# First-block attention output: the high-part rounding of the gated heads moves from the Scalar engine to GpSimd, with the waits and a-gate prefetch rearranged to match

A Trainium2 kernel in raw Bass, reviewed for correctness before it was run.

## The reference

~~~python
import jax, jax.numpy as jnp
from jax import lax
import numpy as np
import math
D_MODEL = 1024
BATCH = 1
SEQ = 1024
DEPTH = 1
N_META = 16
GRID_W = 64
HEAD_DIM = 64
N_Q_HEADS = 8
N_KV_HEADS = 2
GQA_GROUP = N_Q_HEADS // N_KV_HEADS
ATTN_WIDTH = N_Q_HEADS * HEAD_DIM
KV_WIDTH = N_KV_HEADS * HEAD_DIM
FOURIER_GROUPS = 8
FOURIER_GROUP_DIM = 64
FOURIER_WIDTH = FOURIER_GROUPS * FOURIER_GROUP_DIM
MIX_WIDTH = FOURIER_WIDTH + ATTN_WIDTH
IN_WIDTH = 2 * FOURIER_WIDTH + ATTN_WIDTH + 2 * KV_WIDTH + ATTN_WIDTH
SPLIT_POINTS = (FOURIER_WIDTH, 2 * FOURIER_WIDTH, 2 * FOURIER_WIDTH + ATTN_WIDTH,
                2 * FOURIER_WIDTH + ATTN_WIDTH + KV_WIDTH,
                2 * FOURIER_WIDTH + ATTN_WIDTH + 2 * KV_WIDTH)
Q_BLOCK = 128
ROPE_THETA = 10000.0
AXIS_ROT_DIM = HEAD_DIM // 2
AXIS_N_FREQ = AXIS_ROT_DIM // 2
EPS = 1e-6
def rmsnorm(x, g):
    xf = x.astype(jnp.float32)
    y = xf * lax.rsqrt(jnp.mean(xf * xf, axis=-1, keepdims=True) + EPS)
    return (y * g.astype(jnp.float32)).astype(x.dtype)
def axial_rope_tables(n_tok):
    rows = n_tok // GRID_W
    j = jnp.arange(n_tok, dtype=jnp.int32)
    row = (j // GRID_W - rows // 2).astype(jnp.float32)
    col = (j % GRID_W - GRID_W // 2).astype(jnp.float32)
    freqs = 1.0 / (ROPE_THETA ** (jnp.arange(AXIS_N_FREQ, dtype=jnp.float32) * 2.0 / AXIS_ROT_DIM))
    ang = jnp.concatenate([row[:, None] * freqs, col[:, None] * freqs], axis=-1)
    ang = jnp.concatenate([jnp.zeros((N_META, HEAD_DIM // 2), jnp.float32), ang], axis=0)
    return jnp.cos(ang), jnp.sin(ang)
def apply_rope(x, cos, sin):
    b, h, l, d = x.shape
    xf = x.astype(jnp.float32).reshape(b, h, l, d // 2, 2)
    x0, x1 = xf[..., 0], xf[..., 1]
    out = jnp.stack([x0 * cos - x1 * sin, x0 * sin + x1 * cos], axis=-1)
    return out.reshape(b, h, l, d).astype(x.dtype)
def gqa_block(q_blk, k, v):
    s = jnp.einsum('bkgqd,bksd->bkgqs', q_blk, k).astype(jnp.float32) * (HEAD_DIM ** -0.5)
    p = jax.nn.softmax(s, axis=-1)
    return jnp.einsum('bkgqs,bksd->bkgqd', p.astype(v.dtype), v)
def fourier_branch(f_in, w_fmix, b_fmix):
    b, l, _ = f_in.shape
    f = f_in.reshape(b, l, FOURIER_GROUPS, FOURIER_GROUP_DIM).astype(jnp.float32)
    fr = jnp.real(jnp.fft.fftn(f, axes=(1, 3), norm='ortho')).astype(f_in.dtype)
    out = jnp.einsum('blgc,gcd->blgd', fr, w_fmix) + b_fmix
    return out.reshape(b, l, FOURIER_WIDTH)
def attention_branch(q, k, v, q_g, k_g, cos, sin, n_tok):
    b, l, _ = q.shape
    q = q.reshape(b, l, N_Q_HEADS, HEAD_DIM).transpose(0, 2, 1, 3)
    k = k.reshape(b, l, N_KV_HEADS, HEAD_DIM).transpose(0, 2, 1, 3)
    v = v.reshape(b, l, N_KV_HEADS, HEAD_DIM).transpose(0, 2, 1, 3)
    q = apply_rope(rmsnorm(q, q_g), cos, sin)
    k = apply_rope(rmsnorm(k, k_g), cos, sin)
    q = q.reshape(b, N_KV_HEADS, GQA_GROUP, l, HEAD_DIM)
    out_meta = gqa_block(q[:, :, :, :N_META], k, v)
    n_blk = n_tok // Q_BLOCK
    q_real = q[:, :, :, N_META:].reshape(b, N_KV_HEADS, GQA_GROUP, n_blk, Q_BLOCK, HEAD_DIM)
    q_real = q_real.transpose(3, 0, 1, 2, 4, 5)
    out_real = lax.map(lambda qb: gqa_block(qb, k, v), q_real)
    out_real = out_real.transpose(1, 2, 3, 0, 4, 5).reshape(b, N_KV_HEADS, GQA_GROUP, n_tok, HEAD_DIM)
    out = jnp.concatenate([out_meta, out_real], axis=3).reshape(b, N_Q_HEADS, l, HEAD_DIM)
    return out.transpose(0, 2, 1, 3).reshape(b, l, ATTN_WIDTH)
def first_inputs(seed: int = 0) -> dict:
    key = jax.random.key(seed)
    ks = jax.random.split(key, 10)
    f32 = jnp.float32
    x = jax.random.normal(ks[0], (BATCH, SEQ, D_MODEL), f32)
    meta_tokens = jax.random.normal(ks[1], (N_META, D_MODEL), f32)
    norm_g = 1.0 + 0.05 * jax.random.normal(ks[2], (DEPTH, D_MODEL), f32)
    w_in = jax.random.normal(ks[3], (DEPTH, D_MODEL, IN_WIDTH), f32) * D_MODEL ** -0.5
    w_fmix = jax.random.normal(ks[4], (DEPTH, FOURIER_GROUPS, FOURIER_GROUP_DIM, FOURIER_GROUP_DIM), f32) * FOURIER_GROUP_DIM ** -0.5
    b_fmix = 0.02 * jax.random.normal(ks[5], (DEPTH, FOURIER_GROUPS, FOURIER_GROUP_DIM), f32)
    q_norm_g = 1.0 + 0.05 * jax.random.normal(ks[6], (DEPTH, HEAD_DIM), f32)
    k_norm_g = 1.0 + 0.05 * jax.random.normal(ks[7], (DEPTH, HEAD_DIM), f32)
    w_out = jax.random.normal(ks[8], (DEPTH, MIX_WIDTH, D_MODEL), f32) * MIX_WIDTH ** -0.5
    final_g = 1.0 + 0.05 * jax.random.normal(ks[9], (D_MODEL,), f32)
    return {"x": x, "meta_tokens": meta_tokens, "norm_g": norm_g, "w_in": w_in,
            "w_fmix": w_fmix, "b_fmix": b_fmix, "q_norm_g": q_norm_g, "k_norm_g": k_norm_g,
            "w_out": w_out, "final_g": final_g}
def first_block(x, meta_tokens, norm_g, w_in, w_fmix, b_fmix, q_norm_g, k_norm_g, w_out, final_g):
    b, n_tok, d = x.shape
    cos, sin = axial_rope_tables(n_tok)
    meta = jnp.broadcast_to(meta_tokens.astype(x.dtype)[None], (b, N_META, d))
    h = jnp.concatenate([meta, x], axis=1)
    for i in range(DEPTH):
        u = rmsnorm(h, norm_g[i])
        proj = jnp.einsum('bld,de->ble', u, w_in[i])
        f_in, f_gate, q, k, v, a_gate = jnp.split(proj, SPLIT_POINTS, axis=-1)
        f_out = fourier_branch(f_in, w_fmix[i], b_fmix[i]) * jax.nn.silu(f_gate)
        a_out = attention_branch(q, k, v, q_norm_g[i], k_norm_g[i], cos, sin, n_tok) * jax.nn.silu(a_gate)
        mixed = jnp.concatenate([f_out, a_out], axis=-1)
        h = h + jnp.einsum('ble,ed->bld', mixed, w_out[i])
    h = rmsnorm(h, final_g)
    return h[:, N_META:]
ATT_HEADS = 8
ATT_WIDTH = ATT_HEADS * HEAD_DIM
CONV_GROUPS = 8
CONV_WIDTH = D_MODEL - ATT_WIDTH
CONV_K = 3
FFN_CONV_K = 3
D_FF = 2816
RMS_EPS = 1e-6
IN_COLS = 3 * ATT_WIDTH + 3 * CONV_WIDTH + 2 * D_MODEL
IN_SPLITS = (ATT_WIDTH, 2 * ATT_WIDTH, 3 * ATT_WIDTH,
             3 * ATT_WIDTH + CONV_WIDTH, 3 * ATT_WIDTH + 2 * CONV_WIDTH,
             3 * ATT_WIDTH + 3 * CONV_WIDTH, 3 * ATT_WIDTH + 3 * CONV_WIDTH + D_MODEL)
def rms_norm(x, g):
    xf = x.astype(jnp.float32)
    var = jnp.mean(xf * xf, axis=-1, keepdims=True)
    return (xf * lax.rsqrt(var + RMS_EPS) * g.astype(jnp.float32)).astype(x.dtype)
def causal_dwconv(u, w):
    kw = w.shape[0]
    s = u.shape[1]
    up = jnp.pad(u, ((0, 0), (kw - 1, 0), (0, 0)))
    y = up[:, 0:s, :] * w[0]
    for i in range(1, kw):
        y = y + up[:, i:i + s, :] * w[i]
    return y
def stick_breaking_attention(q, k, v):
    _, _, s, dh = q.shape
    scale = 1.0 / math.sqrt(dh)
    outs = []
    for blk in range(s // Q_BLOCK):
        t0 = blk * Q_BLOCK
        t1 = t0 + Q_BLOCK
        qb = q[:, :, t0:t1]
        kb = k[:, :, :t1]
        vb = v[:, :, :t1]
        z = jnp.einsum("bhqd,bhkd->bhqk", qb, kb).astype(jnp.float32) * scale
        t_idx = t0 + jnp.arange(Q_BLOCK)[:, None]
        s_idx = jnp.arange(t1)[None, :]
        strict = s_idx < t_idx
        log_keep = jnp.where(strict, jax.nn.log_sigmoid(-z), 0.0)
        later = lax.cumsum(log_keep, axis=3, reverse=True) - log_keep
        w = jnp.where(strict, jnp.exp(jax.nn.log_sigmoid(z) + later), 0.0)
        outs.append(jnp.einsum("bhqk,bhkd->bhqd", w, vb.astype(jnp.float32)))
    return jnp.concatenate(outs, axis=2).astype(q.dtype)
def second_inputs(seed: int = 0) -> dict:
    key = jax.random.key(seed)
    ks = jax.random.split(key, 14)
    f32 = jnp.float32
    def nrm(k, shape, fan_in):
        return jax.random.normal(k, shape, f32) * (fan_in ** -0.5)
    def gain(k):
        return 1.0 + 0.05 * jax.random.normal(k, (DEPTH, D_MODEL), f32)
    return {
        "x": jax.random.normal(ks[0], (BATCH, SEQ, D_MODEL), f32),
        "norm_mix_pre": gain(ks[1]),
        "w_in": nrm(ks[2], (DEPTH, D_MODEL, IN_COLS), D_MODEL),
        "conv_mix_w": nrm(ks[3], (DEPTH, CONV_K, CONV_WIDTH), CONV_K),
        "w_att_branch": nrm(ks[4], (DEPTH, ATT_WIDTH, D_MODEL), ATT_WIDTH),
        "w_conv_branch": nrm(ks[5], (DEPTH, CONV_WIDTH, D_MODEL), CONV_WIDTH),
        "w_out": nrm(ks[6], (DEPTH, D_MODEL, D_MODEL), D_MODEL),
        "norm_mix_post": gain(ks[7]),
        "norm_ffn_pre": gain(ks[8]),
        "w_up": nrm(ks[9], (DEPTH, D_MODEL, 2 * D_FF), D_MODEL),
        "conv_ffn_w": nrm(ks[10], (DEPTH, FFN_CONV_K, 2 * D_FF), FFN_CONV_K),
        "w_down": nrm(ks[11], (DEPTH, D_FF, D_MODEL), D_FF),
        "norm_ffn_post": gain(ks[12]),
    }
def second_block(x, norm_mix_pre, w_in, conv_mix_w, w_att_branch, w_conv_branch, w_out,
              norm_mix_post, norm_ffn_pre, w_up, conv_ffn_w, w_down, norm_ffn_post):
    b, s, _ = x.shape
    for l in range(DEPTH):
        h = rms_norm(x, norm_mix_pre[l])
        proj = h @ w_in[l]
        q, k, v, cb, cc, cx, g_att, g_conv = jnp.split(proj, IN_SPLITS, axis=-1)
        def heads(t):
            return t.reshape(b, s, ATT_HEADS, HEAD_DIM).transpose(0, 2, 1, 3)
        o = stick_breaking_attention(heads(q), heads(k), heads(v))
        y_att = o.transpose(0, 2, 1, 3).reshape(b, s, ATT_WIDTH) @ w_att_branch[l]
        y_conv = (cb * causal_dwconv(cc * cx, conv_mix_w[l])) @ w_conv_branch[l]
        merged = jax.nn.sigmoid(g_att) * y_att + jax.nn.sigmoid(g_conv) * y_conv
        x = x + rms_norm(merged @ w_out[l], norm_mix_post[l])
        h = rms_norm(x, norm_ffn_pre[l])
        u = causal_dwconv(h @ w_up[l], conv_ffn_w[l])
        a, g = jnp.split(u, 2, axis=-1)
        f = (jax.nn.gelu(g, approximate=True) * a) @ w_down[l]
        x = x + rms_norm(f, norm_ffn_post[l])
    return x
def setup_inputs(seed=0):
    out = dict(first_inputs(seed))
    for name, value in second_inputs(seed + 1).items():
        if name != "x":
            out[name + "_2"] = value
    return out
def reference(
    x, meta_tokens, norm_g, w_in, w_fmix, b_fmix, q_norm_g, k_norm_g, w_out, final_g,
    norm_mix_pre_2, w_in_2, conv_mix_w_2, w_att_branch_2, w_conv_branch_2, w_out_2,
    norm_mix_post_2, norm_ffn_pre_2, w_up_2, conv_ffn_w_2, w_down_2, norm_ffn_post_2,
):
    x = first_block(
        x, meta_tokens, norm_g, w_in, w_fmix, b_fmix, q_norm_g, k_norm_g, w_out, final_g,
    )
    return second_block(
        x, norm_mix_pre_2, w_in_2, conv_mix_w_2, w_att_branch_2, w_conv_branch_2, w_out_2,
        norm_mix_post_2, norm_ffn_pre_2, w_up_2, conv_ffn_w_2, w_down_2, norm_ffn_post_2,
    )
_drawn_inputs = setup_inputs
def setup_inputs(seed=0):
    import zlib
    import numpy as np
    out = dict(_drawn_inputs(seed))
    spreads = {}
    factors = {'b_fmix': 4.271, 'q_norm_g': 8.0, 'k_norm_g': 8.0}
    for name, (base, spread) in spreads.items():
        noise = np.random.default_rng([zlib.crc32(name.encode()), seed]).standard_normal(out[name].shape)
        drawn = base * np.exp(spread * noise) if base else spread * noise
        out[name] = __import__('jax').numpy.asarray(drawn.astype(out[name].dtype))
    for name, factor in factors.items():
        out[name] = (out[name] * factor).astype(out[name].dtype)
    return out
~~~

## The kernel before

This version passed the check below.

Parts that the change does not touch are left out, as marked.

~~~python
from contextlib import ExitStack
import concourse.bass as bass
import numpy as np
from concourse import mybir
F32 = mybir.dt.float32
F32R = mybir.dt.float32r
ALU = mybir.AluOpType
ACT = mybir.ActivationFunctionType
AX = mybir.AxisListType.X
P = 128
D = 1024
KT = D // P
N_TOK = 1024
TT = N_TOK // P
META = 16
POS = N_TOK + META
EPS = 1e-6
DH = 64
HEADS = 8
KV_HEADS = 2
GROUP = HEADS // KV_HEADS
FW = 512
FOLD = POS // 2
FOLDS = 521
REST = FOLDS - 4 * P
REST_HI = 32
REST_LO = 64
REST_ROWS = 80
HALF = FOLD // 2
SLOT = 4 * HALF
WCH = 1024
KEYS = 1044
KPART = KEYS // 3
KTILES = 9
FF = 2816
FT = FF // P
PAIR = 2 * P
PAIRS = HEADS * TT // 2
NEG = -2.0 ** 100
LAG = 3
META_VLO = 32
META_LO = 64
META_ROWS = 80
MIX_ORDER = (4, 5, 0, 1, 2, 3, 6, 7)
VROWS = FT * 2 + 4 + 4
EXP_AND_LN = 6
F_GATE_PAIRS = (1, 2, 3, 1)
A_GATE_PAIRS = (2, 3, 2, 3)
GATE1 = 1792
STEPS = HEADS * TT
GATES = [(kind, f) for f in range(KT) for kind in ("ga", "gc")]
CONVS = [[(kind, f) for kind in ("cc", "cx", "cb")] for f in range(4)]
BESIDE = (CONVS[0][1:2] + GATES[0:1] + CONVS[0][2:] + GATES[1:3] + CONVS[1][:1]
# ... lines 54 to 56 left out
SEGMENTS = (6, 6, 7, 8)
UNIT = 2 * KT * 3
HALF_UNIT = UNIT // 2
COVER = 20
AHEAD = 3 * UNIT + COVER
LAST = 20
C_FIN = 0
C_DFT = C_FIN + 4
C_KV = C_DFT + 4
C_FGATE = C_KV + 2
C_Q = C_FGATE + 4
C_AGATE = C_Q + 4
C_OUT = C_AGATE + 4
C_V2 = C_OUT + 8
C_MIX = C_V2 + 4
C_BR = C_MIX + 9 + len(BESIDE)
C_OUT2 = C_BR + KT
C_UP = C_OUT2 + 8
C_DOWN = C_UP + 2 * FT
C_END = C_DOWN + 2 * FT
ORDER = list(range(C_OUT2 + 4)) + [C_UP, C_UP + 1] + list(range(C_OUT2 + 4, C_UP))
def turn_of(c):
    return ORDER.index(c) if c < C_UP + 2 else c
T_DFT = 0
T_KV = T_DFT + 32
T_Q = T_KV + KTILES
T_OUT = T_Q + TT
T_V2 = T_OUT + 2 * TT
T_OUT2 = T_V2 + TT
U_FGATE = 0
U_AGATE = 4
U_UP = 8
FIRST = [(TT,)] + [(t, t + 1) for t in range(0, TT, 2)]
FIRST_TILES = [t for group in FIRST for t in group]
FIN = [(0, 0), (1, 0), (2, 0), (0, 1), (1, 1), (2, 1), (3, 0), (3, 1)] + [(f, c) for c in (2, 3) for f in range(4)]
FIN_TILES = {2: (2, 3), 4: (4,), 5: (5,), 6: (6,), 7: (7,)}
# ... lines 93 to 131 left out
BORDERS = [2 * TT * s - 2 for s in range(1, 4)]
MIX = mix_units()
SLICES = mix_slices()
# ... lines 135 to 143 left out
DONE = beside_done()
# ... lines 145 to 155 left out
PASSES = conv_passes()
# ... lines 157 to 171 left out
DOWN_LOOPS = (FT - 6) // 4
SEMS = """
# ... lines 174 to 178 left out
pr_sq pr_rope pr_t pr_hi pr_done kv_khh kv_kll kv_vhi vv_meta kdup
sc_half sc_mm sc_max sc_exp pt_mm pt_zero pt_hi pt_lo pt_meta av_mm ag_in0 ag_in1 o_inv o_bank o_out o_hi o_lo
mf_in mf_hi mf_done op_in0 op_in1 gains_in x1_out x1_stored
causal_in causal_set st_a st_v z_mm z_l z_e z_w wt_mm wt_hi wt_lo av2_mm at_hi at_out ones_set vh_hi vh_set
# ... lines 183 to 187 left out
def two_block_kernel(nc, a, const, scratch, out):
    ctx = ExitStack()
    with ctx:
        S = {name: ctx.enter_context(nc.semaphore(name)) for name in SEMS}
        TM = tm_signals()
# ... lines 193 to 197 left out
        TOP = (nc.sbuf_top - base) // 4
        WS = at("w_staging", [P, 2, SLOT], 0)
        WR = at("w_ring", [P, 4, 2, SLOT], 2 * SLOT, F32R)
        c0 = 10 * SLOT
        IDENT = at("ident", [P, P], c0)
        VEC = at("vectors", [P, 3, VROWS], c0 + 128)
        SS = at("sumsq", [P, 16], c0 + 288)
        LN = at("ln", [P, 16], c0 + 304)
        YY = at("rsqrt_guess", [P, 16], c0 + 320)
        MM = at("mean", [P, 16], c0 + 336)
        YA = at("newton_a", [P, 16], c0 + 352)
        YB = at("newton_b", [P, 16], c0 + 368)
        RSTD = at("rstd", [P, 16], c0 + 384)
        RX = at("rstd_x", [P, 16], c0 + 400)
        ZERO = at("zero", [P, 8], c0 + 688)
        NB = at("minus_max", [P, 6], c0 + 424)
        IDR = at("ident_r", [P, P], c0 + 432, F32R)
        CAUSAL = at("causal", [P, P], c0 + 560, F32R)
        c1 = c0 + 696
        ROPE = at("rope", [P, 4, KTILES, DH], c1)
# ... lines 218 to 221 left out
        XN = {}
# ... lines 223 to 226 left out
        GB = at("gain", [P, D], R2 + 12288)
        GROW = at("gain_rows", [KT, P], c1)
        GCOL = at("gain_columns", [P, KT], c1 + P)
        XALL = at("x_tiles", [P, KTILES, D], R2)
        FC = at("f_in", [P, 2, 2, 4, FW], R2, F32R)
        FCT = at("f_in_rest", [P, 2, FW], R2 + 8192, F32R)
        TAILR = at("dft_tail_raw", [P, 4, HALF], R2 + 9216)
        DE = at("dft", [P, 2, 2, 4, HALF], R2 + 9216, F32R)
        ROPER = at("rope_raw", [P, 2, KTILES, DH], R2 + 11296)
        GAINS = at("qk_gains", [P, 2, DH], R2 + 12448)
        FSUM = at("fold_sum", [P, 2, 2, FOLDS], R2 + 11296)
        TAIL = at("dft_tail", [P, 4, HALF], R2 + 13384, F32R)
        FRAW = at("f_in_t", [P, 4, POS], R2 + 14424)
        VROW = at("vector_rows", [VROWS, 3, P], R2 + 18584)
        JUNK0 = at("junk0", [P, D], R2 + 20224)
        CWRAW = at("channel_raw", [P, 2, P], R2 + 19456)
        WBD = at("w_fmix_blocks", [P, 4, P], R2 + 19712)
        CW = at("channel_w", [P, 2, 2, 4, P], R2 + 20224, F32R)
        CHA = at("channel_a", [P, 2, HALF], R1 + 16640)
        FT1 = at("f_out", [P, 4, N_TOK], R2 + 15824)
        A1 = at("u", [P, 2, KT, POS], R1, F32R)
        KSQ = at("k_square", [P, 2, FW], R2)
        KYN = at("k_normed", [P, FW], R2 + 1024)
        KYC = at("k_times_cos", [P, FW], R2 + 1536)
        KYS = at("k_times_sin", [P, FW], R2 + 2048)
        KRQ = at("k_rotated", [P, 2, FW], R2 + 2560)
        GE = at("gate_e", [P, 2, N_TOK], R2 + 3584)
        KV = at("k_v", [P, KTILES, PAIR], R2 + 5632)
        QS = at("q_stack", [P, HEADS, N_TOK], R2, F32R)
        KHH = at("k_hi_hi", [P, KV_HEADS, KEYS], R2 + 8192, F32R)
        KLL = at("k_lo_lo", [P, KV_HEADS, KEYS], R2 + 10280, F32R)
        VV = at("v_hi_ones_lo", [P, KTILES, KV_HEADS, 3 * DH], R2 + 12368, F32R)
        T0 = R2 + 15824
        YN = at("normed", [P, FW], T0)
        YC = at("times_cos", [P, FW], T0 + 512)
        YS = at("times_sin", [P, FW], T0 + 1024)
        SQ = at("square", [P, 2, FW], T0 + 4144)
        RQ = at("rotated", [P, 2, FW], T0 + 5168)
        GE2 = at("gate_e2", [P, 2, N_TOK], T0 + 2088)
        PR = at("probs", [P, 2, KEYS], T0)
        AG = at("a_gate", [P, 2, FW], T0 + 2088)
        RC = at("row_sum_inv", [DH, FW], T0 + 3112)
        OT = at("attended", [P, 4, PAIR], T0 + 3624)
        PT = at("probs_t", [P, 2, TT, 4 * P], R1, F32R)
        PTM = at("probs_t_meta", [P, 4 * P], T0 + 4648, F32R)
        GE3 = at("gate_e3", [P, N_TOK], T0 + 5168)
        MIXA = at("mixed_a", [P, 2, 4, N_TOK], R1 + 9216, F32R)
        MFR = at("mixed_f_raw", [P, 4, N_TOK], R2)
        MIXF = at("mixed_f", [P, 2, 4, N_TOK], R1, F32R)
        H = at("h", [P, TT, D], R2)
        XR = at("x_again", [P, 2, FW], R2 + 13312)
        GF = at("final_gain", [P, D], R2 + 14336)
        JUNK = at("junk", [P, D], R2 + 15360)
        A2 = at("h2", [P, 2, KT, N_TOK], R1, F32R)
        B = R1 + 16384
# ... lines 282 to 284 left out
        ZL = at("softplus_part", [P, 2, N_TOK], B + 6144)
        ZS = at("softplus", [P, 3, N_TOK], B + 8192)
        WT = at("stick_w_t", [P, 2, TT, 2 * P], B + 11264, F32R)
        VH = at("v2_split", [P, TT, 2, 2, DH], B + 15360, F32R)
        VR = at("v2", [P, TT, FW], B + 17408)
        AT = at("att_out", [P, 2, PAIR], B + 21504)
        GT = at("gate_out", [P, 2, FW], B + 22016)
        PROD = at("cc_cx", [P, N_TOK + 2], c1)
        CY = at("conv_y", [P, N_TOK], c1 + 1032)
        CAUSALR = at("causal_raw", [P, P], c1 + 2056)
        ONE = at("one", [P, 2], c0 + 416)
        CTR = at("conv_raw", [P, 4, N_TOK], B)
        CTC = (at("conv_hi", [P, 4, N_TOK], B + 4096, F32R), at("conv_lo", [P, 4, N_TOK], B, F32R))
        ATR = at("att_raw", [P, 4, N_TOK], B + 17408)
        ATC = (at("att_hi", [P, 4, N_TOK], B + 8192, F32R), at("att_lo", [P, 4, N_TOK], B + 17408, F32R))
        GLD = at("merge_gates", [P, 2, 2, N_TOK], B + 12288)
        MT = at("merged", [P, 2, N_TOK], c1)
        MR = at("merged_split", [P, 2, KT, N_TOK], R1, F32R)
        Y = at("mix_out", [P, TT, D], R2)
        GP = at("post_gain", [P, D], R2 + 13312)
        JUNK2 = at("junk2", [P, D], R2 + 14336)
        XRR = at("x1_again", [P, 2, D], R2 + 15360)
        SIDE = at("w_side", [P, 2, 2, SLOT], R2 + 17408, F32R)
        UB = at("up_buf", [P, 2, N_TOK], c1)
        A4 = at("ffn_in", [P, 2, KT, N_TOK], R1, F32R)
        FFT = at("ffn_mid", [P, FT, N_TOK], TOP - FT * N_TOK)
        FS = at("ffn_split", [P, 2, 2, 2, FW], R1, F32R)
        FSL = at("ffn_split_last", [P, 4, 2, FW], R1 + 12288, F32R)
        Y2 = at("ffn_out", [P, 4, D], R1 + 4096)
        XF = at("x2_again", [P, 2, D], R1 + 8192)
        GL = at("last_gain", [P, D], R1 + 10240)
        JUNK3 = at("junk3", [P, D], R1 + 11264)
        PB = ctx.enter_context(nc.psum_tensor("psum", [P, 8, 512], F32))
# ... lines 318 to 329 left out
        def tokens_of(u):
            return (META + P * u, P) if u < TT else (0, META)
        def pair_place(p):
            r = DH * (p // 4 % 2)
            return slice(r, r + DH), slice(PAIR * (p % 4), PAIR * (p % 4) + PAIR), p % 4
# ... lines 335 to 367 left out
        for name, shape in (("gates", (2, D, N_TOK)), ("att", (512, N_TOK)), ("conv", (512, N_TOK))):
            scratch[name] = nc.dram_tensor(f"scratch_{name}", shape, F32, kind="Internal").ap()
# ... lines 370 to 385 left out
        def _(sp):
# ... lines 387 to 390 left out
            for n, c in enumerate(ORDER):
                if c == 2:
                    small_loads(sp)
                if c == C_BR:
                    sp.wait_ge(S["vh_set"], HEADS)
                    sp.wait_ge(S["vh_hi"], HEADS)
                    for b in range(2):
                        sp.wait_ge(S[f"at_st{b}"], 16 * (PAIRS // 4 * 3 // 2))
                    for f in range(3):
                        sp.dma_start(ATR[:, f, :], scratch["att"][P * f:P * f + P, :]).then_inc(S["as_in"], 16)
# ... lines 401 to 434 left out
        def _(pool):
            def split(c, s, hi, lo, width, staged, free):
# ... lines 437 to 439 left out
                w = width - 8
                pool.tensor_tensor(hi[:, w:width], WS[:, s, w:width], ZERO[:, :], ALU.add)
                pool.tensor_scalar(hi[:, 0:w], WS[:, s, 0:w], 1.0, 0.0, ALU.mult, ALU.add).then_inc(S["w_hi"], 1)
                pool.wait_ge(S["w_hi"], c + 1)
                pool.tensor_tensor(lo[:, 0:width], WS[:, s, 0:width], plain(hi[:, 0:width]),
                                   ALU.subtract).then_inc(S["w_split"], 1)
            pool.memset(ONE[:, 1:2], 1.0).then_inc(S["zero_set"], 1)
            pool.memset(ZERO[:, :], 0.0).then_inc(S["zero_set"], 1)
            pool.wait_ge(S["zero_set"], 2)
            peeled = C_KV + 4
            staged = [0, 0]
            for c in range(peeled):
                staged[c % 2] += 16 * len(w_dram[c][1])
                split(c, c % 2, *slot(c), w_dram[c][0], staged[c % 2], c - 3 if c >= 4 else None)
            pool.wait_ge(S["tm_free"], T_KV)
            pool.memset(plain(VV[:, TT, :, :]), 0.0).then_inc(S["vv_set"], 1)
            pool.memset(plain(VV[:, 0:TT, :, DH:2 * DH]), 1.0).then_inc(S["vv_set"], 1)
            pool.wait_ge(S["vv_set"], 2)
            pool.memset(plain(VV[0:META, TT, :, DH:2 * DH]), 1.0).then_inc(S["vv_set"], 1)
            pool.memset(plain(VV[META_LO:META_LO + META, TT, :, DH:2 * DH]), 1.0).then_inc(S["vv_set"], 1)
            pool.wait_ge(S["vv_set"], 4)
            def run(c_from, c_to, parts):
                whole = (c_to - c_from) // 4 * 4
                if whole:
                    with pool.Fori(0, whole // 4) as i:
                        for k in range(4):
                            c = c_from + k
                            split(i * 4 + c, c % 2, *slot(c), WCH,
                                  i * (32 * parts) + (staged[c % 2] + 16 * parts * (k // 2 + 1)), i * 4 + (c - 3))
                    for x in range(2):
                        staged[x] += 8 * parts * whole
                for c in range(c_from + whole, c_to):
                    staged[c % 2] += 16 * parts
                    split(c, c % 2, *slot(c), WCH, staged[c % 2], c - 3)
            run(peeled, C_OUT + 3, 1)
            pool.wait_ge(S["w_split"], C_OUT + 3)
            def gated(p):
                row, _, buf = pair_place(p)
                b = p // 2
                pool.wait_ge(S["o_bank"], p + 1)
                pool.wait_ge(S[f"ag_in{b % 2}"], 16 * (b // 2 + 1))
                pool.tensor_tensor(OT[row, buf, :], OT[row, buf, :], AG[row, b % 2, PAIR * (p % 2):PAIR * (p % 2) + PAIR],
                                   ALU.mult).then_inc(S["o_out"], 1)
            def gated_lo(p):
                row, col, buf = pair_place(p)
                pool.wait_ge(S["o_hi"], p + 1)
                pool.tensor_tensor(MIXA[row, 1, p // 8, col], OT[row, buf, :], plain(MIXA[row, 0, p // 8, col]),
                                   ALU.subtract).then_inc(S["o_lo"], 1)
            pool.wait_ge(S["pr_t"], KTILES + TT)
            pool.memset(plain(PTM[:, :]), 0.0).then_inc(S["pt_zero"], 1)
            pool.wait_ge(S["pt_zero"], 1)
            for i in range(STEPS):
                t = slice(P * (i % 4), P * (i % 4) + P)
                pool.wait_ge(S["pt_hi"], 3 * i + 3)
                if i >= 7:
                    pool.wait_ge(S["o_out"], (i - 7) // 2 + 1)
                if i >= 10:
                    pool.wait_ge(S["o_lo"], (i - 10) // 2 + 1)
                pool.tensor_scalar(PTM[META_VLO:META_VLO + META, t], plain(PTM[0:META, t]), 1.0, 0.0,
                                   ALU.mult, ALU.add).then_inc(S["pt_meta"], 1)
                pool.wait_ge(S["pt_meta"], i + 1)
                if i == 1:
                    run(C_OUT + 3, C_OUT + 4, 1)
                    pool.wait_ge(S["w_split"], C_OUT + 4)
                if i >= 6 and i % 2 == 0:
                    gated((i - 6) // 2)
                if i >= 9 and i % 2:
                    gated_lo((i - 9) // 2)
            gated(PAIRS - 3)
            gated_lo(PAIRS - 4)
            gated(PAIRS - 2)
            gated_lo(PAIRS - 3)
            gated(PAIRS - 1)
            gated_lo(PAIRS - 2)
            gated_lo(PAIRS - 1)
            run(C_OUT + 4, C_BR, 1)
            run(C_BR, C_OUT2, 2)
            for n in range(C_OUT2, C_UP + 4):
                c = ORDER[n] if n < len(ORDER) else n
                staged[n % 2] += 16
                if c == C_UP + 2:
                    pool.wait_ge(S["nt_xn"], N_A4 + TT)
                if c in (C_UP, C_UP + 1):
                    split(n, n % 2, SIDE[:, c - C_UP, 0, :], SIDE[:, c - C_UP, 1, :], WCH, staged[n % 2], C_OUT2)
                else:
                    split(n, n % 2, *slot(c), WCH, staged[n % 2], c - 3)
            run(C_UP + 4, C_END, 1)
        @block.tensor
        def _(pe):
# ... lines 529 to 813 left out
            def mix_stat(u, j):
# ... lines 815 to 817 left out
                elif u == 0:
                    pe.wait_ge(S["o_lo"], PAIRS // 4 * (k - 3))
                m = MIXF if k < 4 else MIXA
                return (m[:, x, k % 4, P * u:P * u + P] for x in range(2))
            tm_units(T_OUT, TT, C_OUT, 4, FW, mix_stat, lead=2,
                     before=lambda u: pe.wait_ge(S["o_bank"], PAIRS - 3 + u) if 2 <= u < 4 else None)
            tm_units(T_OUT + TT, TT, C_OUT + 4, 4, FW, mix_stat, follows=True, lead=2,
                     after=lambda u: transpose_tile(N_A2 + u - LAG, N_A2, N_A2) if LAG <= u < TT - 1 else None)
# ... lines 826 to 916 left out
            def branch(f, br):
# ... lines 918 to 925 left out
                elif (f, br) == (2, 0):
                    pe.wait_ge(S["at_out"], PAIRS)
                    pe.wait_ge(S["wt_lo"], turned(STEPS))
                elif (f, br) == (1, 1):
# ... lines 930 to 1021 left out
        def _(act):
# ... lines 1023 to 1030 left out
            def load_tables():
                act.add_instruction(mybir.InstLoadActFuncSet(
                    name=nc.get_next_instruction_name(), act_func_set_id=EXP_AND_LN,
                    engine=mybir.EngineType.Activation, ins=[], outs=[]))
            def guess(rows, col, n, scale, by_vector, step=1):
                ss, ln, yy = (b[0:rows, col:col + step * (n - 1) + 1:step] for b in (SS, LN, YY))
                if by_vector:
                    jobs[1] += 1
# ... lines 1039 to 1223 left out
            store_a_gate(0)
            a_gate(2)
            load_tables()
            store_a_gate(1)
            store_a_gate(2)
            def load_a_gate(b):
                h, c = divmod(b, 2)
                r = DH * (h % 2)
                if h == 6 and c == 0:
                    act.wait_ge(S["gate3_stored"], 16)
                act.dma_start(AG[r:r + DH, b % 2, :], scratch["a_gate"][DH * h:DH * h + DH, FW * c:FW * c + FW])\
                   .then_inc(S[f"ag_in{b % 2}"], 16)
            def probs_hi(i, groups=range(3)):
                t = i % 4
                if t % 2 == 0 and i >= 4:
                    act.wait_ge(S["av_mm"], i // 2 - 1)
                for g in groups:
                    n = 3 * i + g
                    act.wait_ge(S["pt_mm"], n + 1)
                    if g == 2:
                        act.activation(PTM[0:META, P * t:P * t + P], PB[0:META, 5, 0:P], ACT.Copy).then_inc(S["pt_hi"], 1)
                    else:
                        act.activation(PT[:, 0, 4 * g:4 * g + 4, P * t:P * t + P],
                                       PB[:, 3 + g, :].rearrange("p (k n) -> p k n", n=P), ACT.Copy).then_inc(S["pt_hi"], 1)
            def row_sum_inv(p):
                act.wait_ge(S["av_mm"], p + 1)
                if p >= 2:
                    act.wait_ge(S["o_bank"], p - 1)
                rc = RC[:, PAIR * (p % 2):PAIR * (p % 2) + PAIR]
                link(act.activation(rc, PB[DH:P, 6 + p % 2, 0:PAIR], ACT.Ln))
                act.activation(rc, rc, ACT.Exp, scale=-1.0).then_inc(S["o_inv"], 1)
            def attended_hi(p):
                row, col, buf = pair_place(p)
                act.wait_ge(S["o_out"], p + 1)
                act.activation(MIXA[row, 0, p // 8, col], OT[row, buf, :], ACT.Copy).then_inc(S["o_hi"], 1)
                if p % 2 and p // 2 + 2 < 2 * HEADS:
                    load_a_gate(p // 2 + 2)
            for i in range(HEADS * TT):
                if i == 1:
                    a_gate_half(0)
                if i == 2:
                    act.wait_ge(S["w_used"], C_OUT)
                    act.wait_ge(S["pt_zero"], 1)
                    probs_hi(0)
                if i == 5:
                    act.wait_ge(S["fm_free"], U_AGATE + 4)
                    act.dma_start(scratch["a_gate"][3 * P:4 * P, :], GE3[:, :]).then_inc(S["gate3_stored"], 16)
                    load_a_gate(0)
                    load_a_gate(1)
                if i >= 2:
                    probs_hi(i - 1, range(2))
                act.wait_ge(S["sc_max"], i + 1)
                for b in range(3):
                    act.activation(PR[:, i % 2, KPART * b:KPART * (b + 1)], PB[:, b, 0:KPART], ACT.Exp,
                                   bias=NB[:, i % 2:i % 2 + 1], scale=-1.0).then_inc(S["sc_exp"], 1)
                if i >= 2:
                    probs_hi(i - 1, range(2, 3))
                if i == 3:
                    a_gate_half(1)
                if i >= 5 and i % 2:
                    row_sum_inv((i - 5) // 2)
                if i >= 8 and i % 2 == 0:
                    attended_hi((i - 8) // 2)
                if i == HEADS * TT // 2 + 2:
                    act.dma_start(MFR[:, :, :], scratch["mixed_f"].rearrange("(k p) n -> p k n", p=P)).then_inc(S["mf_in"], 16)
            probs_hi(HEADS * TT - 1)
            row_sum_inv(PAIRS - 2)
            attended_hi(PAIRS - 4)
            attended_hi(PAIRS - 3)
            act.wait_ge(S["mf_in"], 16)
            act.wait_ge(S["av_mm"], PAIRS)
            for f in range(4):
                act.activation(MIXF[:, 0, f, :], MFR[:, f, :], ACT.Copy).then_inc(S["mf_hi"], 1)
                if f == 0:
                    row_sum_inv(PAIRS - 1)
                if f in (1, 2):
                    attended_hi(PAIRS - 3 + f)
            act.dma_start(GF[:, :], a["final_g"].partition_broadcast(P)).then_inc(S["gains_in"], 16)
            act.dma_start(GB[:, :], a["norm_mix_pre_2"][0, :].partition_broadcast(P)).then_inc(S["gains_in"], 16)
            def load_residual(m):
                c, u = divmod(m, TT)
                act.dma_start(XR[:, m % 2, :], a["x"][0, P * u:P * u + P, FW * c:FW * c + FW]).then_inc(S[f"op_in{m % 2}"], 16)
            load_residual(0)
            load_residual(1)
            for m in range(2, TT + 2):
                act.wait_ge(S["tm_free"], T_OUT + m - 1)
                load_residual(m)
            def hi_of_tile(n, dst, t):
                act.wait_ge(S["nt_mm"], n + 1)
                act.activation(dst[:, 0, :, P * t:P * t + P], pair_tiles(n % 2), ACT.Copy).then_inc(S["nt_hi"], 1)
            def value_copy(u):
                ready(T_V2 + u)
                act.activation(VR[:, u, :], PB[:, tm_bank(T_V2 + u), :], ACT.Copy).then_inc(S["tm_free"], 1)
            load_tables()
            for s in range(TT + LAG):
                if s < TT:
                    act.wait_ge(S["tm_free"], T_OUT + TT + s + 1)
                    if s + 2 < TT:
                        load_residual(TT + s + 2)
                    link(act.activation(JUNK[:, :], H[:, s, :], ACT.Square, accum_out=SS[:, s:s + 1]))
                if 1 <= s <= TT:
                    t = s - 1
                    act.wait_ge(S["x1_out"], t + 1)
                    act.dma_start(scratch["x1"][P * t:P * t + P, :], H[:, t, :]).then_inc(S["x1_stored"], 16)
                    link(act.activation(JUNK[:, :], H[:, t, :], ACT.Square, accum_out=SS[:, 8 + t:9 + t]))
                guess_pair(s)
                if s >= LAG:
                    hi_of_tile(N_A2 + s - LAG, A2, s - LAG)
# ... lines 1332 to 1411 left out
            def store_attended(p):
                row = slice(DH * (p // 4 % 2), DH * (p // 4 % 2) + DH)
                first, col = DH * (p // 4), P * (stick_tile(2 * p) // 2 * 2)
                act.wait_ge(S["at_out"], p + 1)
                act.dma_start(scratch["att"][first:first + DH, col:col + PAIR], AT[row, p % 2, :])\
                   .then_inc(S[f"at_st{p % 2}"], 16)
            def store_conv(f):
# ... lines 1419 to 1458 left out
            for f in range(4):
                split_hi(CTR, CTC[0], f, "ct_in", 64, "ct_hi")
            store_attended(PAIRS - 1)
            evacuate((STEPS + 1, 0))
            evacuate((STEPS + 1, 2))
# ... lines 1464 to 1466 left out
            for b in range(2):
                act.wait_ge(S[f"at_st{b}"], 8 * PAIRS)
            act.dma_start(ATR[:, 3, :], scratch["att"][P * 3:P * 4, :]).then_inc(S["as_in"], 16)
            for b in range(2):
# ... lines 1471 to 1602 left out
        def _(v):
# ... lines 1604 to 1609 left out
            def link(ins):
                v.wait_ge(S["v_chain"], mark(ins))
            def refine(rows, col, n, scale, dst, step=1):
                jobs[0] += 1
                ss, m, y, ya, yb, dst = (b[0:rows, col:col + step * (n - 1) + 1:step] for b in (SS, MM, YY, YA, YB, dst))
                v.wait_ge(S["rs_y"], jobs[0])
                mark(v.tensor_scalar(m, ss, scale, EPS, ALU.mult, ALU.add))
                link(v.scalar_tensor_tensor(out=ya, in0=y, scalar=-0.5, in1=y, op0=ALU.mult, op1=ALU.mult))
                link(v.tensor_tensor(yb, ya, m, ALU.mult))
                link(v.scalar_tensor_tensor(out=dst, in0=yb, scalar=1.5, in1=y, op0=ALU.add, op1=ALU.mult))
            def ready(n):
                name, value = TM[n]
# ... lines 1622 to 1651 left out
            def fold(f):
# ... lines 1653 to 1656 left out
                v.tensor_copy(both[:, 0, 0:FOLD + 1:FOLD], u[:, 0:FOLD + 1:FOLD]).then_inc(S["fold_sum"], 1)
                v.tensor_tensor(both[:, 0, 1:FOLD], u[:, 1:FOLD], u[:, POS - 1:FOLD:-1], ALU.add).then_inc(S["fold_sum"], 1)
                v.tensor_tensor(both[:, 1, 0:FOLD - 1], u[:, 1:FOLD], u[:, POS - 1:FOLD:-1],
                                ALU.subtract).then_inc(S["fold_sum"], 1)
# ... lines 1661 to 1722 left out
            for h in range(2):
# ... lines 1724 to 1732 left out
                for j in range(4):
# ... lines 1734 to 1740 left out
                    v.tensor_tensor(FT1[:, j, last:last - (HALF - drop):-1], CHA[:, j % 2, 0:HALF - drop],
                                    PB[:, tm_bank(n + 1), 0:HALF - drop], ALU.add).then_inc(S["tm_free"], 1)
            def rotate(m, square, rows, nh):
                w, col = nh * DH, 8 * (m % 2)
                heads = lambda b: b.rearrange("p (g d) -> p g d", d=DH)
                v.wait_ge(S["pr_sq"], m + 1)
                v.reduce_sum(SS[0:rows, col:col + nh], heads(square[0:rows, m % 2, 0:w]), AX).then_inc(S["rs_ss"], 1)
            def rotate_rest(n, m, q, t, rows, nh, src, YN, YC, YS, RQ):
                w, col = nh * DH, 8 * (m % 2)
                heads = lambda b: b.rearrange("p (g d) -> p g d", d=DH)
                pairs = lambda b: b.rearrange("p (g f e) -> p g f e", f=DH // 2, e=2)
                refine(rows, col, nh, 1.0 / DH, RSTD)
                ins = v.tensor_tensor(heads(YN[0:rows, 0:w]), heads(src[0:rows, 0:w]),
                                      RSTD[0:rows, col:col + nh].unsqueeze(2).broadcast_to([rows, nh, DH]), ALU.mult)
                if q == 0:
                    ins.then_inc(S["tm_free"], 1)
# ... lines 1757 to 1764 left out
                if m >= 2:
                    v.wait_ge(S["pr_t"], m - 1)
                v.tensor_tensor(RQ[0:rows, m % 2, 0:w], YC[0:rows, 0:w], YS[0:rows, 0:w], ALU.add).then_inc(S["pr_rope"], 1)
            def k_rotate(u):
                rotate_rest(T_KV + u, u, 1, u, tokens_of(u)[1], KV_HEADS, KV[:, u, :], KYN, KYC, KYS, KRQ)
# ... lines 1770 to 1832 left out
            def attended(p):
                row, col, buf = pair_place(p)
                v.wait_ge(S["o_inv"], p + 1)
                if p == 0:
                    v.wait_ge(S["gate_stored"], 96)
                if p >= 4:
                    v.wait_ge(S["o_lo"], p - 3)
                v.tensor_tensor(OT[row, buf, :], PB[0:DH, 6 + p % 2, 0:PAIR],
                                RC[:, PAIR * (p % 2):PAIR * (p % 2) + PAIR], ALU.mult).then_inc(S["o_bank"], 1)
            for i in range(HEADS * TT):
# ... lines 1843 to 1858 left out
            probs_lo(HEADS * TT - 1)
            attended(PAIRS - 3)
            attended(PAIRS - 2)
            for f in range(4):
                v.wait_ge(S["mf_hi"], f + 1)
                v.tensor_tensor(MIXF[:, 1, f, :], MFR[:, f, :], plain(MIXF[:, 0, f, :]), ALU.subtract).then_inc(S["mf_done"], 1)
                if f == 0:
                    attended(PAIRS - 1)
            v.wait_ge(S["mf_done"], 4)
            def residual(m):
# ... lines 1869 to 1871 left out
                v.tensor_tensor(H[:, u, FW * c:FW * c + FW], PB[:, tm_bank(T_OUT + m), :], XR[:, m % 2, :],
                                ALU.add).then_inc(S["tm_free"], 1)
            for m in range(TT):
                residual(m)
# ... lines 1876 to 1907 left out
            def exponent(i):
# ... lines 1909 to 1914 left out
                first = last - n + 1
                link(v.scalar_tensor_tensor(out=soft[:, first:last + 1], in0=z, scalar=0.0, in1=l, op0=ALU.max, op1=ALU.add))
                link(v.tensor_tensor_scan(ZL[:, i % 2, n - 1::-1], ONE[:, 0:1].broadcast_to([P, n]),
                                          soft[:, last:first - 1 if first else None:-1], 0.0, ALU.mult, ALU.add))
                v.tensor_tensor(s, z, l, ALU.subtract).then_inc(S["z_e"], 1)
            def weights_lo(i, g):
# ... lines 1921 to 1929 left out
            def attended2(p):
                row = slice(DH * (p // 4 % 2), DH * (p // 4 % 2) + DH)
                v.wait_ge(S["av2_mm"], p + 1)
                if p >= 2:
                    v.wait_ge(S[f"at_st{p % 2}"], 16 * (p // 2))
                v.tensor_copy(AT[row, p % 2, :], PB[0:DH, 5, 0:PAIR]).then_inc(S["at_hi"], 1)
                v.wait_ge(S["at_hi"], p + 1)
                v.tensor_tensor(AT[row, p % 2, :], PB[DH:P, 5, 0:PAIR], AT[row, p % 2, :], ALU.add).then_inc(S["at_out"], 1)
            nf = 2 * FT
            def evacuate(place):
# ... lines 1940 to 1953 left out
            def conv_pass(f, h, tap):
# ... lines 1955 to 1962 left out
                else:
                    v.wait_ge(S["cv_y"], 6 * f + 3 * h + tap)
                    v.scalar_tensor_tensor(out=CY[:, cols], in0=taken, scalar=weight, in1=CY[:, cols],
                                           op0=ALU.mult, op1=ALU.add).then_inc(S["cv_y"], 1)
            def late_sum(i):
                return i >= 3 and i % 2 and i < STEPS - 1 and stick_width(i + 1) <= 4
# ... lines 1969 to 1975 left out
            for i in range(STEPS + 1):
# ... lines 1977 to 1996 left out
                elif i % (2 * TT) == 5 and i > 2 * TT:
                    values_lo(i // (2 * TT), 1)
            attended2(PAIRS - 1)
            for f in range(4):
                v.wait_ge(S["ct_hi"], f + 1)
# ... lines 2002 to 2005 left out
            for f in range(KT):
# ... lines 2007 to 2013 left out
                v.wait_ge(S["mg_free"], 2 * f + 2)
                v.tensor_tensor(MT[:, 0, :], MT[:, 0, :], MT[:, 1, :], ALU.add).then_inc(S["mg_t"], 1)
                v.wait_ge(S["mr_hi"], f + 1)
                v.tensor_tensor(MR[:, 1, f, :], MT[:, 0, :], plain(MR[:, 0, f, :]), ALU.subtract).then_inc(S["mr_done"], 1)
            v.wait_ge(S["gains2_in"], 32)
            for s in range(TT + LAG):
# ... lines 2020 to 2022 left out
                if s < TT:
                    link(v.scalar_tensor_tensor(out=Y[:, s, :], in0=Y[:, s, :], scalar=RX[:, s:s + 1], in1=GP[:, :],
                                                op0=ALU.mult, op1=ALU.mult))
                    v.wait_ge(S[f"xr_in{s % 2}"], 16 * (s // 2 + 1))
                    v.tensor_tensor(Y[:, s, :], Y[:, s, :], XRR[:, s % 2, :], ALU.add).then_inc(S["x2_out"], 1)
                if 1 <= s <= TT:
                    t = s - 1
                    normalise(N_A4, t, Y[:, t, :], RX[:, 8 + t:9 + t])
            v.sem_inc(S["up_f"], 1)
            def up_steps(i, last):
                for s in range(4):
# ... lines 2034 to 2040 left out
                    v.scalar_tensor_tensor(out=UB[:, g, 1:N_TOK], in0=up[:, 0:N_TOK - 1], scalar=w1,
                                           in1=UB[:, g, 1:N_TOK], op0=ALU.mult, op1=ALU.add).then_inc(S["up_s"], 1)
                    v.wait_ge(S["up_s"], i * 4 + (s + 1))
                    v.scalar_tensor_tensor(out=UB[:, g, 2:N_TOK], in0=up[:, 0:N_TOK - 2], scalar=w0,
                                           in1=UB[:, g, 2:N_TOK], op0=ALU.mult, op1=ALU.add).then_inc(S["fm_free"], 1)
                    if g:
                        v.wait_ge(S["up_g"], i * 2 + (q + 1))
# ... lines 2048 to 2057 left out
            def finish(half, s):
# ... lines 2059 to 2062 left out
                v.wait_ge(S[f"xf_in{m % 2}"], 16 * (m // 2 + 1))
                v.tensor_tensor(Y2[:, s, :], Y2[:, s, :], XF[:, m % 2, :], ALU.add).then_inc(S["f_out"], 1)
            def last_lo(half, j):
                v.wait_ge(S["dn_hi"], FT * half + j + 1)
# ... lines 2067 to 2087 left out
            for t in range(4):
                m = 4 + t
                refine(P, t, 1, 1.0 / D, RSTD)
                for h in range(2 if t == 3 else 1):
# ... lines 2092 to 2094 left out
                    if h == 0:
                        v.wait_ge(S[f"xf_in{m % 2}"], 16 * (m // 2 + 1))
                    v.tensor_tensor(Y2[:, t, cols], Y2[:, t, cols], XF[:, m % 2, cols], ALU.add).then_inc(S["f_out"], 1)
def weight_chunks(a, const):
    def token_major(w, first, n, order=None):
# ... lines 2100 to 2121 left out
def constants():
# ... lines 2123 to 2126 left out
    j = np.arange(N_TOK)
    row, col = j // grid - (N_TOK // grid) // 2, j % grid - grid // 2
    freqs = 1.0 / (10000.0 ** (np.arange(axis) * 2.0 / (2 * axis)))
    ang = np.concatenate([row[:, None] * freqs, col[:, None] * freqs], axis=-1)
    cos, sin = np.repeat(np.cos(ang), 2, axis=1), np.repeat(np.sin(ang), 2, axis=1)
    sin[:, 0::2] *= -1.0
# ... lines 2133 to 2155 left out
_INS = ["x", "meta_tokens", "norm_g", "w_in", "w_fmix", "b_fmix", "q_norm_g", "k_norm_g", "w_out", "final_g",
        "norm_mix_pre_2", "w_in_2", "conv_mix_w_2", "w_att_branch_2", "w_conv_branch_2", "w_out_2",
        "norm_mix_post_2", "norm_ffn_pre_2", "w_up_2", "conv_ffn_w_2", "w_down_2", "norm_ffn_post_2"]
_SCRATCH = {"mixed_f": (512, N_TOK), "a_gate": (512, N_TOK), "x1": (N_TOK, D), "merged": (2 * P, N_TOK), "x2": (N_TOK, D)}
def kernel(**inputs):
# ... lines 2161 to 2164 left out
    for name in _INS:
        array = np.ascontiguousarray(inputs[name])
        arrays[f"in_{name}"] = array
        a[name] = nc.dram_tensor(f"in_{name}", array.shape, mybir.dt.from_np(array.dtype), kind="ExternalInput").ap()
    for name, array in constants().items():
        arrays[f"const_{name}"] = array
        const[name] = nc.dram_tensor(f"const_{name}", array.shape, F32, kind="ExternalInput").ap()
    scratch = {name: nc.dram_tensor(f"scratch_{name}", shape, F32, kind="Internal").ap()
               for name, shape in _SCRATCH.items()}
    out = nc.dram_tensor("out_0", (1, N_TOK, D), F32, kind="ExternalOutput").ap()
# ... lines 2175 to 2178 left out
~~~

## The change

The Scalar engine carries the exponentials, the reciprocal row sums and most of the transposed-probability copies of the first attention loop, so the change takes one copy per pair `p` away from it. GpSimd already multiplies the attended tile by its gate in `gated`. It now also writes the float32r high part into `MIXA` there, after waiting for its own product, and `gated_lo` subtracts that part as before. The Scalar engine keeps only the prefetch of the next a-gate block, renamed `gate_ahead`, and waits on `o_out` only when a load follows.

~~~diff
--- before.py
+++ after.py
@@ -473,14 +473,17 @@
                     split(c, c % 2, *slot(c), WCH, staged[c % 2], c - 3)
             run(peeled, C_OUT + 3, 1)
             pool.wait_ge(S["w_split"], C_OUT + 3)
             def gated(p):
-                row, _, buf = pair_place(p)
+                row, col, buf = pair_place(p)
                 b = p // 2
                 pool.wait_ge(S["o_bank"], p + 1)
                 pool.wait_ge(S[f"ag_in{b % 2}"], 16 * (b // 2 + 1))
                 pool.tensor_tensor(OT[row, buf, :], OT[row, buf, :], AG[row, b % 2, PAIR * (p % 2):PAIR * (p % 2) + PAIR],
                                    ALU.mult).then_inc(S["o_out"], 1)
+                pool.wait_ge(S["o_out"], p + 1)
+                pool.tensor_scalar(MIXA[row, 0, p // 8, col], OT[row, buf, :], 1.0, 0.0,
+                                   ALU.mult, ALU.add).then_inc(S["o_hi"], 1)
             def gated_lo(p):
                 row, col, buf = pair_place(p)
                 pool.wait_ge(S["o_hi"], p + 1)
                 pool.tensor_tensor(MIXA[row, 1, p // 8, col], OT[row, buf, :], plain(MIXA[row, 0, p // 8, col]),
@@ -491,9 +494,9 @@
             for i in range(STEPS):
                 t = slice(P * (i % 4), P * (i % 4) + P)
                 pool.wait_ge(S["pt_hi"], 3 * i + 3)
                 if i >= 7:
-                    pool.wait_ge(S["o_out"], (i - 7) // 2 + 1)
+                    pool.wait_ge(S["o_hi"], (i - 7) // 2 + 1)
                 if i >= 10:
                     pool.wait_ge(S["o_lo"], (i - 10) // 2 + 1)
                 pool.tensor_scalar(PTM[META_VLO:META_VLO + META, t], plain(PTM[0:META, t]), 1.0, 0.0,
                                    ALU.mult, ALU.add).then_inc(S["pt_meta"], 1)
@@ -1251,13 +1254,11 @@
                     act.wait_ge(S["o_bank"], p - 1)
                 rc = RC[:, PAIR * (p % 2):PAIR * (p % 2) + PAIR]
                 link(act.activation(rc, PB[DH:P, 6 + p % 2, 0:PAIR], ACT.Ln))
                 act.activation(rc, rc, ACT.Exp, scale=-1.0).then_inc(S["o_inv"], 1)
-            def attended_hi(p):
-                row, col, buf = pair_place(p)
-                act.wait_ge(S["o_out"], p + 1)
-                act.activation(MIXA[row, 0, p // 8, col], OT[row, buf, :], ACT.Copy).then_inc(S["o_hi"], 1)
+            def gate_ahead(p):
                 if p % 2 and p // 2 + 2 < 2 * HEADS:
+                    act.wait_ge(S["o_out"], p + 1)
                     load_a_gate(p // 2 + 2)
             for i in range(HEADS * TT):
                 if i == 1:
                     a_gate_half(0)
@@ -1282,23 +1283,23 @@
                     a_gate_half(1)
                 if i >= 5 and i % 2:
                     row_sum_inv((i - 5) // 2)
                 if i >= 8 and i % 2 == 0:
-                    attended_hi((i - 8) // 2)
+                    gate_ahead((i - 8) // 2)
                 if i == HEADS * TT // 2 + 2:
                     act.dma_start(MFR[:, :, :], scratch["mixed_f"].rearrange("(k p) n -> p k n", p=P)).then_inc(S["mf_in"], 16)
             probs_hi(HEADS * TT - 1)
             row_sum_inv(PAIRS - 2)
-            attended_hi(PAIRS - 4)
-            attended_hi(PAIRS - 3)
+            gate_ahead(PAIRS - 4)
+            gate_ahead(PAIRS - 3)
             act.wait_ge(S["mf_in"], 16)
             act.wait_ge(S["av_mm"], PAIRS)
             for f in range(4):
                 act.activation(MIXF[:, 0, f, :], MFR[:, f, :], ACT.Copy).then_inc(S["mf_hi"], 1)
                 if f == 0:
                     row_sum_inv(PAIRS - 1)
                 if f in (1, 2):
-                    attended_hi(PAIRS - 3 + f)
+                    gate_ahead(PAIRS - 3 + f)
             act.dma_start(GF[:, :], a["final_g"].partition_broadcast(P)).then_inc(S["gains_in"], 16)
             act.dma_start(GB[:, :], a["norm_mix_pre_2"][0, :].partition_broadcast(P)).then_inc(S["gains_in"], 16)
             def load_residual(m):
                 c, u = divmod(m, TT)
~~~

## The check

The check is the build for the chip, then a run in the instruction-level simulator with its race detector on. The run must end, and the outputs must be finite and agree with the reference within bounds. The ways it can end:

A. it passes
B. a data race: two accesses to the same memory (SBUF, PSUM or DRAM) that nothing orders, a PSUM bank conflict among them
C. a semaphore race: a wait that different increments can meet, or an increment or clear that is not ordered with a wait and can change what the wait sees
D. deadlock or hang: instructions wait on each other for ever, whether the build finds the cycle, the simulator stops, or the run times out
E. NaN or inf turns up in an output or on the way
F. wrong values: finite, but they differ from the reference by more than the check allows
G. a read of memory that was never written or still holds another tile's data, or an access out of bounds
H. the build refuses the kernel: no space, an operand or instruction that the hardware rules do not allow, or a check of the builder such as low-precision accumulation
I. the chip stops the program with an error

## The review, before the run

**New read after write on GpSimd.** `gated(p)` writes `OT[row, buf, :]` and signals `o_out`. It then executes `pool.wait_ge(S["o_out"], p + 1)` before the `tensor_scalar` reads that tile. The p+1 increments of `gated(0..p)` meet this wait exactly. `gated_lo(p)` waits `o_hi >= p + 1`, which the same engine has already issued. Both dependencies have a semaphore and do not lean on program order.

**Counts.**
- In the loop, `gated((i-6)//2)` runs at even i from 6 to 62, giving p = 0..28. `gated_lo((i-9)//2)` runs at odd i from 9 to 63, giving p = 0..27.
- The tail adds `gated` 29, 30, 31 and `gated_lo` 28..31. That makes 32 increments each of `o_out`, `o_hi` and `o_lo`.
- The changed wait `o_hi >= (i-7)//2 + 1` needs 1 at i=7 and 8, and 2 at i=9 and 10. `gated(0)` is issued at i=6 and `gated(1)` at i=8, so every wait looks back to issued work. It is also stronger than the old `o_out` wait.

**Deadlock.** GpSimd gains only waits on its own earlier instructions and loses a wait on the Scalar engine. `gate_ahead(p)` runs at Scalar step 2p+8 and needs `gated(p)` from GpSimd step 2p+6. That step needs `probs_hi(2p+6)`, which the Scalar engine issues at step 2p+7, and `o_inv` for p, issued at step 2p+5. Vector's `attended(p)` needs `o_lo >= p-3`, which is GpSimd step 2p+1. No cycle appears.

**AG reuse.** Block b is read by pairs 2b and 2b+1. The load of b+2 is issued only for odd p, after `act.wait_ge(S["o_out"], p + 1)`, so both reads are finished. Dropping the wait for even p loses nothing. Blocks 0 and 1 load at i=5, and p = 1, 3, …, 27 load blocks 2..15. The tail calls 28..31 load nothing. Each `ag_in` semaphore still has one load in flight.

**OT reuse.** Pairs p and p+8 share rows and buffer. Vector waits `o_lo >= p-3` before writing, and `gated_lo` follows the high-part read on GpSimd.

**MIXA's first write, now up to two steps earlier.** The high half is R1+9216 to R1+13312, inside the low part of `A1`. `PT` ends at R1+8192, so they do not meet. The Scalar engine waits `w_used >= C_OUT` before `probs_hi(0)`, which signals `pt_hi`, and GpSimd step 0 waits for that. All matmuls that read `A1` are therefore ordered before the new writer.

**MIXA's reader and later overwrites.** TensorE waits `o_lo` at 8, 16, 24, 32 for k = 4..7. Each such count follows the matching `o_hi`, so both parts are covered. `A2` writes come after TensorE results that follow those waits.

**Ordering that used to pass through the Scalar engine.** `o_lo` formerly implied Scalar progress through `attended_hi`. Vector still has `o_inv`, issued later than that copy's predecessors, and GpSimd still has `pt_hi`. At the end, `MIXF` has its own `mf_hi` and `mf_done`, and its overwrite of `PT` waits `av_mm >= PAIRS`. Banks 6 and 7 are released through `o_bank`. The mixing-order code that waits on `mf_done` is partly left out, so this is the place that deserves the least trust.

**Legality and numerics.** The operands are [64, 256] on matching partitions, both in SBUF, so the PSUM page's ban on GpSimd operands does not apply. The same `tensor_scalar` form with 1.0 and 0.0 already writes float32r for the weights in `split`. The low part subtracts whatever rounding was stored, so hi plus lo still recovers the product.

**Names.** Every visible call of `attended_hi` is replaced, and `gated` now unpacks `col`.

**Semaphore races.** `o_hi` has one incrementing engine, as before. Consecutive unwaited increments in the tail match the pattern `o_out` already had in the passing version.

Chances: A 93%, B 3%, C 1%, D 1%, E 0.3%, F 0.7%, G 0.3%, H 0.5%, I 0.2%.

Forecast: A.

## The result

The version passed the check. It also gave the right result on a Trainium2 chip.

## An earlier try

An earlier version of this change failed with a data race:

~~~text
RaceCondition: Serialization hazard (Pool instruction with Q7 core 2 writing SBUF partitions 32-47 then Pool instruction with Q7 core 0 writing SBUF partitions 32-47): the earlier instruction is Pool instruction #99 and engine Pool is only synchronized with Pool instructions through #98 when the current instruction issues; two Q7 cores both reading, or both writing, the same 16 SBUF partitions at the same time can corrupt data and hang the Pool engine (seen on trn2 hardware). Make the Pool engine wait for the earlier instruction's completion before it issues the current one.
Earlier instruction:
I-635 :  PL TensorScalarPtr wait:S[o_out]>=1 out=[dt.float32r@mixed_a_113_set:[[8192, 64], [1, 256]]] in=[dt.float32@attended_109_set:[[1024, 64], [1, 256]], 1, 0] op0=AluOpType.mult reverse0=False op1=AluOpType.add reverse1=False apply_transpose=False is_tensor_scalar_addr=False is_scalar_tensor_tensor=False is_tensor_tensor_scan=False negate_second_output=False  update:S[o_hi]++1
Current instruction:
[cut]
~~~

From that version to this one:

~~~diff
--- before.py
+++ after.py
@@ -489,19 +489,19 @@
                 pool.tensor_tensor(MIXA[row, 1, p // 8, col], OT[row, buf, :], plain(MIXA[row, 0, p // 8, col]),
                                    ALU.subtract).then_inc(S["o_lo"], 1)
             pool.wait_ge(S["pr_t"], KTILES + TT)
             pool.memset(plain(PTM[:, :]), 0.0).then_inc(S["pt_zero"], 1)
             pool.wait_ge(S["pt_zero"], 1)
             for i in range(STEPS):
                 t = slice(P * (i % 4), P * (i % 4) + P)
                 pool.wait_ge(S["pt_hi"], 3 * i + 3)
                 if i >= 7:
-                    pool.wait_ge(S["o_out"], (i - 7) // 2 + 1)
+                    pool.wait_ge(S["o_hi"], (i - 7) // 2 + 1)
                 if i >= 10:
                     pool.wait_ge(S["o_lo"], (i - 10) // 2 + 1)
                 pool.tensor_scalar(PTM[META_VLO:META_VLO + META, t], plain(PTM[0:META, t]), 1.0, 0.0,
                                    ALU.mult, ALU.add).then_inc(S["pt_meta"], 1)
                 pool.wait_ge(S["pt_meta"], i + 1)
                 if i == 1:
                     run(C_OUT + 3, C_OUT + 4, 1)
                     pool.wait_ge(S["w_split"], C_OUT + 4)
                 if i >= 6 and i % 2 == 0:
~~~

## Which parts matter

Each of these was run through the same check:

- the change without its part at lines 483 to 483 (from `def gated_lo(p):`) of the kernel before: deadlocked ("DeadlockException: Deadlock detected! / simulate(): machine quiescent with 46 timeline(s) still parked — deadlock: /   core 0 I-11664: parked on SemWait { wait: SyncWait { sync_type: semaphore, id: 183, ant_name: Some("o_out"), wait_mode: sem_ge_imm, wait_value: Some(2), wait_reg: None }, receive_overhead_ns: 4 }")
- the change without its part at lines 495 to 495 (from `pool.wait_ge(S["o_out"], (i - 7) // 2 + 1)`) of the kernel before: failed with a data race ("RaceCondition: Serialization hazard (Pool instruction with Q7 core 2 writing SBUF partitions 32-47 then Pool instruction with Q7 core 0 writing SBUF partitions 32-47): the earlier instruction is Pool instruction #99 and engine Pool is only synchronized with Pool instructions through #98 when the current instruction issues; two Q7 cores both reading, or both writing, the same 16 SBUF partitions at the same time can corrupt data and hang the Pool engine (seen on trn2 hardware). Make the Pool engine wait for the earlier instruction's completion before it is")

## Why

**The Pool engine's partition-shifting move.** This place decides the case.

- Each trip runs `pool.tensor_scalar(PTM[META_VLO:META_VLO + META, t], plain(PTM[0:META, t]), 1.0, 0.0,`. With `META = 16` and `META_VLO = 32` it reads partitions 0-15 and writes 32-47.
- On trip i=6, `gated(0)` runs after that trip's move, and the next Pool instruction is the move of trip 7. `pair_place(0)` gives r = 0, so the new copy writes `MIXA` on partitions 0-63, and 32-47 belong to core 2.
- The two writes go to different buffers. They share only the 16 partitions and come from different cores, so no byte overlap points at the hazard.

**What orders them now.** The wait at the top of the next trip is `pool.wait_ge(S["o_hi"], (i - 7) // 2 + 1)`.

- At i=7 it needs 1, which only the copy of `gated(0)` supplies. At i=9 it needs 2, given by `gated(1)` on trip 8. Each odd trip from i=7 therefore waits for the last instruction of the `gated` before it.
- Even trips from i=10 follow a `gated_lo`, and the unchanged `o_lo` wait covers that: at i=10 it needs 1, given by `gated_lo(0)` on trip 9.
- In the other direction, `pool.wait_ge(S["pt_meta"], i + 1)` finishes the move before any `gated` or `gated_lo`.

**The slip, shown by the earlier try.** That version kept the wait on `o_out`. Before the change the multiply was the last instruction of `gated`, so `o_out` was enough. With the copy added, `o_out` names the last instruction but one.

- The message says Pool "is only synchronized with Pool instructions through #98" while the earlier instruction is #99. That instruction is printed with `wait:S[o_out]>=1` and `update:S[o_hi]++1`, so it is the copy of `gated(0)`.
- The current instruction is cut. Core 0 writing partitions 32-47 fits the `PTM` move of trip 7, an inference from the code.
- The run without the changed wait fails with the same message, as far as it is printed.

**The copy as the only source of `o_hi`.** Without the two new statements in `gated`, nothing in the visible code increments `o_hi`, because `attended_hi` is gone.

- In Pool's code order the `o_hi >= 1` wait on trip 7 precedes `gated(1)` on trip 8. `gated(0)` on trip 6 has already brought `o_out` to 1.
- In the Scalar engine's code order, `gate_ahead(1)` stands on trip 10 and waits `o_out >= 2`, which only `gated(1)` can give.
- So the Scalar engine waits for Pool, and Pool waits for an increment that no longer exists. The printed parked wait, `o_out` with value 2, matches `gate_ahead(1)`. Pool's own parked wait is not printed.

**The gate buffer.** Block b of `AG` feeds pairs 2b and 2b+1. The next load into that slot follows `act.wait_ge(S["o_out"], p + 1)` for odd p, after both reads. Dropping the wait for even p is safe, because no load follows it.

**Later readers of `MIXA`.** The visible TensorE line waits `o_lo` at 8, 16, 24 and 32, and each `o_lo` follows its `o_hi`.

**Numerics.** `gated_lo` subtracts the stored high part, whichever engine rounded it, so the two parts still stand for the product as before.

**Not settled.** Removing `pool.wait_ge(S["o_out"], p + 1)` inside `gated`: not run. The copy reads the same partitions the multiply wrote, so the same core serves both, and no run shows whether the check needs that wait. Removing the wait in `gate_ahead`: not run. Part of the mixing-order code is left out above.

## On a chip

The result states that this version also gave the right result on a Trainium2 chip, so the pass is backed by a chip run. The tool message says the hazard of the earlier try can corrupt data and hang the Pool engine and was seen on trn2 hardware. Nothing shown says what that earlier try itself would do on a chip.

## The review in hindsight

The forecast was right. Its useful step was the count of the changed wait: "`gated(0)` is issued at i=6 and `gated(1)` at i=8", followed by "It is also stronger than the old `o_out` wait."

There is a real flaw: the review never asked what that wait protects. It treated the wait as a question of counts and deadlock. With the weaker wait left in place those counts would still have worked out, and that version fails with a race.

The section on GpSimd checked only the dependencies through `OT` and `MIXA`. For partitions, the legality section looked only at the new copy, "[64, 256] on matching partitions". The next Pool instruction does not have matching partitions: it reads `PTM[0:META, t]` and writes `PTM[META_VLO:META_VLO + META, t]`. With `META = 16` and `META_VLO = 32`, core 0 writes into 32-47 while the copy of `gated(0)` covers 0-63. Those constants, plus the fact that the copy is now the last instruction of `gated`, would have pointed to the purpose of the wait before any run.

The place named as deserving least trust was the mixing-order code. The runs put the weight on the wait at the head of the Pool loop.

## What to carry to other kernels

When an instruction is appended to a GpSimd sequence, find every later wait that stood for the end of that sequence and check that it now names the new last instruction. The Trainium skill's GPSIMD Engine Reference says consecutive Pool instructions are not a barrier between the Q7 cores. The runs show that two writes to different buffers on the same 16 partitions are refused when different cores make them and Pool has not waited for the earlier one to complete. Give special care to a Pool instruction whose input and output partitions differ, and when a signal moves between engines, make sure some engine still raises it.
